# A change to a kernel

A Trainium2 kernel in Tile. Each change is traced through the code before it is run; then its result is given, and at the end why.

## The inputs

From the reference program:

~~~python
D_MODEL = 1024
BATCH = 1
SEQ = 512
DEPTH = 2
CHUNK = 64
EPS = 1e-6
NEG_INF = -1e30
N_BRANCH = 3
BR_WIDTH = 512
SGU_BLOCK = 128
SGU_GROUPS = 8
SGU_GROUP_DIM = BR_WIDTH // SGU_GROUPS
MLA_HEADS = 8
MLA_NOPE = 64
MLA_ROPE = 32
MLA_V = 64
MLA_QK = MLA_NOPE + MLA_ROPE
MLA_Q_RANK = 256
MLA_KV_RANK = 128
ROPE_BASE = 10000.0
Q_BLOCK = 128
CA_HEADS = 8
CA_HEAD_DIM = BR_WIDTH // CA_HEADS
LEFT_CHUNKS = 8
BAND = (LEFT_CHUNKS + 1) * CHUNK
REL_CLIP = 128
IN_WIDTHS = (BR_WIDTH, BR_WIDTH, BR_WIDTH,
             MLA_Q_RANK, MLA_KV_RANK, MLA_ROPE, BR_WIDTH,
             BR_WIDTH, BR_WIDTH, BR_WIDTH, BR_WIDTH,
             N_BRANCH * D_MODEL)
D_IN = sum(IN_WIDTHS)
kernel_name = "hybrid_sgu_mla_chunkattn_streaming"
_drawn_inputs = setup_inputs
def setup_inputs(seed: int = 0) -> dict:
    key = jax.random.key(seed)
    ks = jax.random.split(key, 16)
    f32 = jnp.float32
    L, D = DEPTH, D_MODEL
    nrm = lambda k, shape, s: jax.random.normal(k, shape, f32) * s
    return {
        "x": jax.random.normal(ks[0], (BATCH, SEQ, D), f32),
        "w_in": nrm(ks[1], (L, D, D_IN), D ** -0.5),
        "pre_g": 1.0 + nrm(ks[2], (L, D), 0.1),
        "post_g": 1.0 + nrm(ks[3], (L, D), 0.1),
        "sgu_ln_g": 1.0 + nrm(ks[4], (L, BR_WIDTH), 0.1),
        "sgu_ln_b": nrm(ks[5], (L, BR_WIDTH), 0.02),
        "sgu_w": nrm(ks[6], (L, SGU_GROUPS, SGU_BLOCK, SGU_BLOCK), SGU_BLOCK ** -0.5),
        "sgu_b": 1.0 + nrm(ks[7], (L, SGU_GROUPS, SGU_BLOCK), 0.1),
        "mla_q_norm_g": 1.0 + nrm(ks[8], (L, MLA_Q_RANK), 0.1),
        "mla_kv_norm_g": 1.0 + nrm(ks[9], (L, MLA_KV_RANK), 0.1),
        "mla_w_uq": nrm(ks[10], (L, MLA_Q_RANK, MLA_HEADS * MLA_QK), MLA_Q_RANK ** -0.5),
        "mla_w_ukv": nrm(ks[11], (L, MLA_KV_RANK, MLA_HEADS * (MLA_NOPE + MLA_V)), MLA_KV_RANK ** -0.5),
        "ca_rel_bias": nrm(ks[12], (L, CA_HEADS, 2 * REL_CLIP + 1), 0.5),
        "w_branch": nrm(ks[13], (L, N_BRANCH, BR_WIDTH, D), BR_WIDTH ** -0.5),
        "gate_b": nrm(ks[14], (L, N_BRANCH, D), 0.1),
        "w_out": nrm(ks[15], (L, D, D), D ** -0.5),
    }
def setup_inputs(seed=0):
    import zlib
    import numpy as np
    out = dict(_drawn_inputs(seed))
    spreads = {}
    factors = {'sgu_ln_b': 4.672, 'mla_q_norm_g': 4.733, 'mla_kv_norm_g': 2.946}
    for name, (base, spread) in spreads.items():
        noise = np.random.default_rng([zlib.crc32(name.encode()), seed]).standard_normal(out[name].shape)
        drawn = base * np.exp(spread * noise) if base else spread * noise
        out[name] = __import__('jax').numpy.asarray(drawn.astype(out[name].dtype))
    for name, factor in factors.items():
        out[name] = (out[name] * factor).astype(out[name].dtype)
    return out
~~~

## The kernel

This version passes the check below.

~~~python
from contextlib import ExitStack
import concourse.bass as bass
import concourse.tile as tile
from concourse import bass_utils, mybir
from concourse.masks import make_identity
from concourse._compat import with_exitstack
F32 = mybir.dt.float32
F32R = mybir.dt.float32r
AF = mybir.ActivationFunctionType
ALU = mybir.AluOpType
AX = mybir.AxisListType
PSUM = bass.MemoryType.PSUM
P = 128
L = 2
D = 1024
S = 512
KT = D // P
TB = S // P
BW = 512
BT = BW // P
H = 8
QK = 96
NOPE = 64
ROPE = 32
HALF = ROPE // 2
EPS = 1e-6
NEG = -1e30
PTS = 384
LAG = 3
RATES = ((8, 3.55), (18, 3.24), (26, 3.3), (32, 3.85), (35, 4.48), (40, 4.84), (99, 3.55))
def f32(ap):
    return ap.bitcast(F32)
@with_exitstack
def trunk_kernel(ctx, tc, x, wtm, wqd, wrv, wqk, wfm, wgate, wbr, wout,
                 cols, post_g, ln_g, ln_b, sgu_wt, rel, csnd, out):
    nc = tc.nc
    v_, s_, g_, t_ = nc.vector, nc.scalar, nc.gpsimd, nc.tensor
    cst = ctx.enter_context(tc.tile_pool(name="cst", bufs=1))
    wp = ctx.enter_context(tc.tile_pool(name="wp", bufs=4))
    wk = ctx.enter_context(tc.tile_pool(name="wk", bufs=1))
    sm = ctx.enter_context(tc.tile_pool(name="sm", bufs=4))
    cs = ctx.enter_context(tc.tile_pool(name="cs", bufs=1))
    psm = ctx.enter_context(tc.tile_pool(name="psm", bufs=3, space=PSUM))
    pss = ctx.enter_context(tc.tile_pool(name="pss", bufs=2, space=PSUM))
    pst = ctx.enter_context(tc.tile_pool(name="pst", bufs=2, space=PSUM))
    pso = ctx.enter_context(tc.tile_pool(name="pso", bufs=1, space=PSUM))
    dr = ctx.enter_context(tc.tile_pool(name="dr", bufs=1, space=bass.MemoryType.DRAM))
    A_h = cst.tile([P, KT, S], F32R, name="A_h")
    A_l = cst.tile([P, KT, S], F32R, name="A_l")
    mrg = cst.tile([P, KT, S], F32, name="mrg")
    YT = cst.tile([P, TB, BW], F32, name="YT")
    X = cst.tile([P, 2 * BT, S], F32R, name="X")
    QR = mrg[:, 5:7, :].rearrange("p a (c d) -> p (a c) d", d=256)
    krp = YT[:, :, 384:384 + ROPE]
    csn = YT[:, :, 416:448]
    cos, sin = csn[:, :, 0:HALF], csn[:, :, HALF:ROPE]
    vt = cst.tile([P, TB, 2 * BW], F32R, name="vt")
    PT_h = cst.tile([P, TB * PTS + P], F32R, name="PT_h")
    PT_l = cst.tile([P, TB * PTS + P], F32R, name="PT_l")
    x1 = dr.tile([S, D], F32, name="x1")
    ident = cs.tile([P, P], F32, name="ident")
    make_identity(nc, ident)
    mhalf = cs.tile([P, 1], F32, name="mhalf")
    g_.memset(mhalf, -0.5)
    ZB = 3 * PTS + 2 * P
    g_.memset(PT_h[:, ZB:ZB + P].bitcast(F32), 0.0)
    g_.memset(PT_l[:, ZB:ZB + P].bitcast(F32), 0.0)
    cnt = [0]
    def split_w(src_ap, cols, pool=True):
        return split_raw(load_raw(src_ap, cols), cols, pool)
    def load_raw(src_ap, cols):
        raw = wp.tile([P, 1024], F32, name="wraw", tag="wraw", bufs=3)
        nc.sync.dma_start(out=raw[:, :cols], in_=src_ap)
        return raw
    def after(ins, first):
        tc.add_manual_dep(ins.ins, first.ins.name,
                          mybir.DependencyInfo(mybir.DependencyClass.NoSync, mybir.DependencyReason.DATA),
                          reason="order in the queue")
    def split_raw(raw, cols, pool, first=None):
        hi = wp.tile([P, 1024], F32R, name="whi", tag="whi", bufs=4)
        lo = wp.tile([P, 1024], F32R, name="wlo", tag="wlo", bufs=4)
        s_.copy(out=hi[:, :cols], in_=raw[:, :cols])
        e = v_
        if pool:
            cnt[0] += 1
            e = g_ if cnt[0] % 2 == 0 else v_
        i = e.tensor_tensor(out=lo[:, :cols], in0=raw[:, :cols], in1=f32(hi[:, :cols]), op=ALU.subtract)
        if first is not None:
            after(i, first)
        return hi, lo
    def mm3(ps, lh, ll, rh, rl, start, stop):
        t_.matmul(out=ps, lhsT=lh, rhs=rh, start=start, stop=False)
        t_.matmul(out=ps, lhsT=lh, rhs=rl, start=False, stop=False)
        t_.matmul(out=ps, lhsT=ll, rhs=rh, start=False, stop=stop)
    def main():
        return psm.tile([P, S], F32, name="pm", tag="pm")
    def tpsum():
        return pst.tile([P, S], F32, name="pt", tag="pt")
    def small(tag, n, bufs=4):
        return sm.tile([P, n], F32, name=tag, tag=tag, bufs=bufs)
    def rstd_of(ssum, n):
        r = small("rs", 2)
        g_.tensor_scalar(out=r[:, 1:2], in0=ssum, scalar1=1.0 / n, scalar2=EPS, op0=ALU.mult, op1=ALU.add)
        g_.tensor_tensor(out=r[:, 0:1], in0=r[:, 1:2], in1=mhalf[:, 0:1], op=ALU.pow)
        return r
    def rstd_rows(ss):
        r = small("rs", 2)
        v_.scalar_tensor_tensor(out=r[:, 1:2], in0=ss[:, 0:1], scalar=EPS, in1=ss[:, 1:2], op0=ALU.add, op1=ALU.add)
        g_.tensor_tensor(out=r[:, 0:1], in0=r[:, 1:2], in1=mhalf[:, 0:1], op=ALU.pow)
        return r
    def x_rows(tb):
        return mrg[:, 2 * tb:2 * tb + 2, :]
    def qtile(nm):
        return wk.tile([P, S], F32R, name=nm, tag="qk", bufs=12)
    def bk_t(n):
        return wk.tile([P, n], F32, name="bk", tag="bk", bufs=2)
    def tmp_t():
        return wk.tile([P, S], F32, name="tmp", tag="tmp", bufs=3)
    def p_t(qb):
        return wk.tile([P, (qb + 1) * P], F32, name=f"pp{qb}", tag=f"pp{qb}", bufs=1)
    def norm_x(tb, c):
        xr = x_rows(tb)
        ss = small("ss", 2)
        j = tmp_t()
        for hf in range(2):
            s_.activation(out=j, in_=xr[:, hf, :], func=AF.Square, scale=D ** -0.5, accum_out=ss[:, hf:hf + 1])
        r = rstd_rows(ss)
        for hf in range(2):
            xs = tmp_t()
            i = v_.tensor_scalar(out=xs, in0=xr[:, hf, :], scalar1=r[:, 0:1], scalar2=None, op0=ALU.mult)
            pt = tpsum()
            for k in range(4):
                t_.transpose(pt[:, k * P:(k + 1) * P], xs[:, k * P:(k + 1) * P], ident)
            for k in range(4):
                d = hf * 4 + k
                sl = (slice(None), d, slice(tb * P, (tb + 1) * P))
                pg = c["pre"][:, d:d + 1]
                s_.activation(out=A_h[sl], in_=pt[:, k * P:(k + 1) * P], func=AF.Copy, scale=pg)
                v_.scalar_tensor_tensor(out=A_l[sl], in0=pt[:, k * P:(k + 1) * P], scalar=pg,
                                        in1=f32(A_h[sl]), op0=ALU.mult, op1=ALU.subtract)
        return i
    def load_consts(l):
        t = cs.tile([P, 4 * KT + H + 3], F32, name=f"col_{l}")
        nc.sync.dma_start(out=t, in_=cols[l])
        c = {"pre": t[:, 0:KT], "gb": t[:, KT:4 * KT], "sb": t[:, 4 * KT:4 * KT + H], "mg": t[:, 4 * KT + H:]}
        c["gbh"] = cs.tile([P, 3 * KT], F32, name=f"gbh_{l}")
        g_.tensor_scalar(out=c["gbh"], in0=c["gb"], scalar1=0.5, scalar2=None, op0=ALU.mult)
        return c
    def tm_unit(pieces, n, tb, c0=0, c1=None):
        c1 = n if c1 is None else c1
        ps = main()
        tbs = slice(tb * P, (tb + 1) * P)
        for j, (hi, lo) in enumerate(pieces):
            for kk in range(2):
                kt = 2 * j + kk
                cs = slice(kk * n + c0, kk * n + c1)
                mm3(ps[:, :c1 - c0], A_h[:, kt, tbs], A_l[:, kt, tbs], hi[:, cs], lo[:, cs], kt == 0, kt == KT - 1)
        return ps
    def fm_unit(src, done):
        hi, lo = split_w(src, 1024)
        ps = main()
        for kt in range(KT):
            mm3(ps, hi[:, kt * P:(kt + 1) * P], lo[:, kt * P:(kt + 1) * P],
                A_h[:, kt, :], A_l[:, kt, :], kt == 0, kt == KT - 1)
            if kt == KT // 2 - 1:
                yield 2.56
        done(ps)
        yield 2.56
    def split_ps(hi, lo, ps, scale=None):
        if scale is None:
            s_.copy(out=hi, in_=ps)
            v_.tensor_tensor(out=lo, in0=ps, in1=f32(hi), op=ALU.subtract)
        else:
            s_.activation(out=hi, in_=ps, func=AF.Copy, scale=scale)
            v_.scalar_tensor_tensor(out=lo, in0=ps, scalar=scale, in1=f32(hi), op0=ALU.mult, op1=ALU.subtract)
    def silu2(ps, long):
        th = tmp_t()
        s_.activation(out=th, in_=ps, func=AF.Tanh, scale=0.5)
        zs = wk.tile([P, S], F32, name="zs", tag="zs", bufs=2) if long else th
        v_.scalar_tensor_tensor(out=zs, in0=th, scalar=1.0, in1=ps, op0=ALU.add, op1=ALU.mult)
        return zs
    def yb_pair():
        return (wk.tile([P, S], F32R, name="ybh", tag="ybh", bufs=4),
                wk.tile([P, S], F32R, name="ybl", tag="ybl", bufs=4))
    def x_pair(k):
        return X[:, k, :], X[:, BT + k, :]
    def gate_units(l, c, i, ys, last):
        for m in range(KT):
            ths = []
            def tanh(ps):
                th = tmp_t()
                s_.activation(out=th, in_=ps, func=AF.Tanh, scale=0.5,
                              bias=c["gbh"][:, i * KT + m:i * KT + m + 1])
                ths.append(th)
            yield from fm_unit(wgate[l, i * KT + m], tanh)
            th = ths[0]
            bh, bl = split_w(wbr[l, i, m], BW)
            pb = main()
            for kt in range(BT):
                mm3(pb, bh[:, kt * P:(kt + 1) * P], bl[:, kt * P:(kt + 1) * P],
                    ys[kt][0], ys[kt][1], kt == 0, kt == BT - 1)
            if i == 0:
                v_.scalar_tensor_tensor(out=mrg[:, m, :], in0=th, scalar=1.0, in1=pb, op0=ALU.add, op1=ALU.mult)
            else:
                v_.scalar_tensor_tensor(out=th, in0=th, scalar=1.0, in1=pb, op0=ALU.add, op1=ALU.mult)
                e = v_ if last else g_
                e.tensor_tensor(out=mrg[:, m, :], in0=mrg[:, m, :], in1=th, op=ALU.add)
            yield 2.56
    def sgu_v(l):
        lng = wk.tile([P, S], F32, name="lng", tag="zs", bufs=2)
        lnb = wk.tile([P, S], F32, name="lnb", tag="zs", bufs=2)
        nc.sync.dma_start(out=lng, in_=ln_g[l:l + 1, :].broadcast_to([P, BW]))
        nc.sync.dma_start(out=lnb, in_=ln_b[l:l + 1, :].broadcast_to([P, BW]))
        pv = [split_w(wtm[l, 0, j], 1024, False) for j in range(4)]
        for tb in range(TB):
            ps = tm_unit(pv, BW, tb)
            st = small("bn", 10, 2)
            mv, r = st[:, 6:8], st[:, 9:10]
            v_.bn_stats(out=st[:, 0:6], in_=ps)
            v_.bn_aggr(out=mv, in_=st[:, 0:6])
            g_.tensor_scalar(out=st[:, 8:9], in0=mv[:, 1:2], scalar1=EPS, scalar2=None, op0=ALU.add)
            g_.tensor_tensor(out=r, in0=st[:, 8:9], in1=mhalf[:, 0:1], op=ALU.pow)
            vn = tmp_t()
            v_.scalar_tensor_tensor(out=vn, in0=ps, scalar=mv[:, 0:1], in1=lng, op0=ALU.subtract, op1=ALU.mult)
            v_.scalar_tensor_tensor(out=vn, in0=vn, scalar=r, in1=lnb, op0=ALU.mult, op1=ALU.add)
            hi, lo = x_pair(tb)
            s_.copy(out=hi, in_=vn)
            v_.tensor_tensor(out=lo, in0=vn, in1=f32(hi), op=ALU.subtract)
            yield 5.1
    def sgu_w(l):
        raw = wp.tile([P, 1024], F32, name="wraw", tag="wraw", bufs=3)
        nc.sync.dma_start(out=raw, in_=sgu_wt[l])
        g_.affine_select(out=raw.rearrange("p (g t) -> p g t", g=H), in_=raw.rearrange("p (g t) -> p g t", g=H),
                         pattern=[[0, H], [1, P]], compare_op=ALU.is_ge, fill=0.0, base=0, channel_multiplier=-1)
        wh, wl = PT_h[:, 0:1024], PT_l[:, 0:1024]
        s_.copy(out=wh, in_=raw)
        v_.tensor_tensor(out=wl, in0=raw, in1=f32(wh), op=ALU.subtract)
    def sgu_mix(l, c):
        wh, wl = PT_h[:, 0:1024], PT_l[:, 0:1024]
        for g in range(H):
            gs = slice(g * P, (g + 1) * P)
            cs = slice(g * 64, (g + 1) * 64)
            ps = pss.tile([P, S], F32, name="ps_s", tag="ps_s")
            po = ps[:, 0:TB * 64].rearrange("p (b c) -> p b c", b=TB)
            mm3(po, wh[:, gs], wl[:, gs], X[:, 0:BT, cs], X[:, BT:2 * BT, cs], True, True)
            s_.activation(out=mrg[:, 0:TB, cs], in_=po, func=AF.Identity, bias=c["sb"][:, g:g + 1])
            if g % 4 == 3:
                yield 1.3
    def sgu_u(l):
        pu = [split_w(wtm[l, 1, j], 1024, False) for j in range(4)]
        for tb in range(TB):
            ps = tm_unit(pu, BW, tb)
            v_.tensor_tensor(out=mrg[:, tb, :], in0=ps, in1=mrg[:, tb, :], op=ALU.mult)
            yield 5.1
    def sgu_zy(l, ys):
        pz = [split_w(wtm[l, 2, j], 1024, False) for j in range(4)]
        def turn(tb):
            pt = tpsum()
            for k in range(BT):
                t_.transpose(pt[:, k * P:(k + 1) * P], mrg[:, tb, k * P:(k + 1) * P], ident)
            tbs = slice(tb * P, (tb + 1) * P)
            split_ps(X[:, 0:BT, tbs], X[:, BT:2 * BT, tbs], pt.rearrange("p (k t) -> p k t", k=BT))
        for tb in range(TB):
            ps = tm_unit(pz, BW, tb)
            if tb > 0:
                turn(tb - 1)
            zs = silu2(ps, False)
            v_.tensor_tensor(out=mrg[:, tb, :], in0=mrg[:, tb, :], in1=zs, op=ALU.mult)
            yield 5.4
        ys += [x_pair(k) for k in range(BT)]
        turn(TB - 1)
        yield 0.4
    def ca_qk(l, kind, p, qk):
        a, b = qtile("qa"), qtile("qb")
        kl = (qtile("kl"), qtile("kl")) if kind else None
        qk[(kind, p)] = (a, b, kl)
        lo, hi = slice(0, 64), slice(64, 128)
        def done(ps):
            if kind == 0:
                for t, r, o in ((a, lo, hi), (b, hi, lo)):
                    s_.activation(out=t[r], in_=ps[r], func=AF.Copy, scale=0.125)
                    v_.scalar_tensor_tensor(out=t[o], in0=ps[r], scalar=0.125, in1=f32(t[r]),
                                            op0=ALU.mult, op1=ALU.subtract)
            else:
                for t, u, r, o in ((a, kl[0], lo, hi), (b, kl[1], hi, lo)):
                    s_.copy(out=t[r], in_=ps[r])
                    v_.tensor_tensor(out=u[r], in0=ps[r], in1=f32(t[r]), op=ALU.subtract)
                    s_.copy(out=t[o], in_=ps[r])
                    g_.tensor_copy(out=u[o], in_=u[r])
        yield from fm_unit(wfm[l, kind * 4 + p], done)
    def z_unit(l, kind, p, zd):
        def done(ps):
            zd[p] = silu2(ps, True)
        yield from fm_unit(wfm[l, kind * 4 + p], done)
    def norm_p(pp, n, se, rc):
        v_.reciprocal(out=rc, in_=se)
        v_.tensor_scalar(out=pp[:, :n], in0=pp[:, :n], scalar1=rc, scalar2=None, op0=ALU.mult)
    def turn_p(pp, qb):
        n = (qb + 1) * P
        pt = tpsum()
        for kb in range(qb + 1):
            t_.transpose(pt[:, kb * P:(kb + 1) * P], pp[:, kb * P:(kb + 1) * P], ident)
        src = pt[:, :n].rearrange("p (k q) -> p k q", k=qb + 1)
        def dst(T):
            b = T[:, qb * P:(qb + 1) * P]
            return bass.AP(b.tensor, b.offset, [list(b.ap[0]), [PTS, qb + 1], [1, P]])
        s_.copy(out=dst(PT_h), in_=src)
        v_.tensor_tensor(out=dst(PT_l), in0=src, in1=f32(dst(PT_h)), op=ALU.subtract)
    def av(h):
        po = pso.tile([P, S], F32, name="po", tag="po")
        for kb in range(TB):
            q0 = min(kb, 2) * P
            n = S - q0
            o = kb * PTS + q0
            lv = vt[:, kb, h * P:(h + 1) * P]
            t_.matmul(out=po[:, q0:], lhsT=lv, rhs=PT_h[:, o:o + n], start=kb == 0, stop=False)
            t_.matmul(out=po[:, q0:], lhsT=lv, rhs=PT_l[:, o:o + n], start=False, stop=kb == TB - 1)
        return po
    def add_halves(po, yo, j):
        tt = tmp_t()
        s_.copy(out=tt[0:64], in_=po[64:128])
        v_.tensor_tensor(out=yo[64 * j:64 * j + 64], in0=po[0:64], in1=tt[0:64], op=ALU.add)
    def finish_y(yo, zs, y, e):
        e.tensor_tensor(out=yo, in0=yo, in1=zs, op=ALU.mult)
        s_.copy(out=y[0], in_=yo)
        v_.tensor_tensor(out=y[1], in0=yo, in1=f32(y[0]), op=ALU.subtract)
        return y
    def split_v(tb, hs, ps_v, nh):
        dv = vt[:, tb, hs * P:(hs + nh) * P].rearrange("p (h s c) -> p h s c", s=2, c=64)
        s_.copy(out=dv[:, :, 0, :], in_=ps_v)
        v_.tensor_tensor(out=dv[:, :, 1, :], in0=ps_v, in1=f32(dv[:, :, 0, :]), op=ALU.subtract)
    def ca_v(l):
        pc = [split_w(wtm[l, 3, j], 1024, False) for j in range(4)]
        for tb in range(TB):
            ps = tm_unit(pc, BW, tb)
            split_v(tb, 0, ps.rearrange("p (h c) -> p h c", c=64), H)
            yield 5.1
    def ca_bias(l, h):
        bias = bk_t(S)
        nc.sync.dma_start(out=bias, in_=rel[l, h])
        g_.memset(bias[0:64, S - 64:S], NEG)
        return bias
    def ca_p(h, qb, q, k, bias):
        j = h % 2
        qs = slice(qb * P, (qb + 1) * P)
        n = (qb + 1) * P
        nn = max(n, 256)
        ps = pss.tile([P, S], F32, name="ps_s", tag="ps_s")
        t_.matmul(out=ps[:, :nn], lhsT=q[j][:, qs], rhs=k[j][:, :nn], start=True, stop=False)
        t_.matmul(out=ps[:, :nn], lhsT=q[j][:, qs], rhs=k[2][j][:, :nn], start=False, stop=True)
        pp = p_t(qb)
        st = small("st", 4)
        mx, nm, se = st[:, 0:1], st[:, 1:2], st[:, 2:3]
        v_.tensor_tensor_reduce(out=pp[:, :n], in0=ps[:, :n], in1=bias[:, S - n:S], scale=1.0, scalar=-3e38,
                                op0=ALU.add, op1=ALU.max, accum_out=mx)
        v_.tensor_scalar(out=nm, in0=mx, scalar1=-1.0, scalar2=None, op0=ALU.mult)
        s_.activation(out=pp[:, :n], in_=pp[:, :n], func=AF.Exp, bias=nm, accum_out=se)
        norm_p(pp, n, st[:, 2:3], st[:, 3:4])
        return pp
    def mla_p(h, qb, t, r, krs):
        a, b, kl = t
        qs = slice(qb * P, (qb + 1) * P)
        n = (qb + 1) * P
        nn = max(n, 256)
        ps = pss.tile([P, S], F32, name="ps_s", tag="ps_s")
        t_.matmul(out=ps[:, :nn], lhsT=a[:, qs], rhs=b[:, :nn], start=True, stop=False)
        t_.matmul(out=ps[:, :nn], lhsT=a[:, qs], rhs=kl[:, :nn], start=False, stop=False)
        t_.matmul(out=ps[:, :nn], lhsT=r[:, qs], rhs=krs[:, :nn], start=False, stop=True)
        v_.memset(ps[0:64, n - 64:n], NEG)
        st = small("st", 4)
        nm, se = st[:, 1:2], st[:, 2:3]
        v_.tensor_reduce(out=nm, in_=ps[:, :n], axis=AX.X, op=ALU.max, negate=True)
        pp = p_t(qb)
        s_.activation(out=pp[:, :n], in_=ps[:, :n], func=AF.Exp, bias=nm, accum_out=se)
        norm_p(pp, n, st[:, 2:3], st[:, 3:4])
        return pp
    def rope(e, x1_, x2_, cs, sn, view):
        ts = [tmp_t(), tmp_t()]
        tv = [view(ts[i // 2][:, (i % 2) * 256:(i % 2) * 256 + 256]) for i in range(4)]
        e.tensor_tensor(out=tv[0], in0=x1_, in1=cs, op=ALU.mult)
        e.tensor_tensor(out=tv[1], in0=x2_, in1=sn, op=ALU.mult)
        e.tensor_tensor(out=tv[2], in0=x1_, in1=sn, op=ALU.mult)
        e.tensor_tensor(out=tv[3], in0=x2_, in1=cs, op=ALU.mult)
        e.tensor_tensor(out=x1_, in0=tv[0], in1=tv[1], op=ALU.subtract)
        e.tensor_tensor(out=x2_, in0=tv[2], in1=tv[3], op=ALU.add)
    def mla_down(l, st, raws, first=None):
        pc = [split_raw(raws[j], 832, False, first) if j < len(raws) else split_w(wqd[l, j], 832, False) for j in range(4)]
        for tb in range(TB):
            ps = tm_unit(pc, 416, tb)
            ss = small("ss", 2)
            j = tmp_t()
            s_.activation(out=j[:, 0:256], in_=ps[:, 0:256], func=AF.Square, accum_out=ss[:, 0:1])
            s_.activation(out=j[:, 256:384], in_=ps[:, 256:384], func=AF.Square, accum_out=ss[:, 1:2])
            s_.copy(out=krp[:, tb, :], in_=ps[:, 384:416])
            rq = rstd_of(ss[:, 0:1], 256)
            rk = rstd_of(ss[:, 1:2], 128)
            v_.tensor_scalar(out=YT[:, tb, 0:256], in0=ps[:, 0:256], scalar1=rq[:, 0:1], scalar2=None, op0=ALU.mult)
            v_.tensor_scalar(out=YT[:, tb, 256:384], in0=ps[:, 256:384], scalar1=rk[:, 0:1], scalar2=None,
                             op0=ALU.mult)
            yield 4.2
        rope(g_, krp[:, :, 0:HALF], krp[:, :, HALF:ROPE], cos, sin,
             lambda t: t[:, 0:64].rearrange("p (a b) -> p a b", b=HALF))
    def mla_c(c, st):
        ct = []
        for k in range(3):
            pt = tpsum()
            for tb in range(TB):
                t_.transpose(pt[:, tb * P:(tb + 1) * P], YT[:, tb, k * P:(k + 1) * P], ident)
            y = yb_pair()
            mg = c["mg"][:, k:k + 1]
            s_.activation(out=y[0], in_=pt, func=AF.Copy, scale=mg)
            v_.scalar_tensor_tensor(out=y[1], in0=pt, scalar=mg, in1=f32(y[0]), op0=ALU.mult, op1=ALU.subtract)
            ct.append(y)
            yield 0.3
        st["ct"] = ct
    def mla_rope(l, st):
        ct = st["ct"]
        wh, wl = split_w(wrv[l], 1024, False)
        for tb in range(TB):
            tbs = slice(tb * P, (tb + 1) * P)
            ps = main()
            for kt in range(2):
                ks = slice(kt * 256, (kt + 1) * 256)
                mm3(ps[:, 0:256], ct[kt][0][:, tbs], ct[kt][1][:, tbs], wh[:, ks], wl[:, ks], kt == 0, kt == 1)
            s_.copy(out=QR[:, tb, :], in_=ps[:, 0:256])
            if tb % 2 == 1:
                yield 1.3
        qv = QR.rearrange("p t (h c) -> p t h c", c=ROPE)
        sh = [P, TB, 4, HALF]
        for hh in range(2):
            q4 = qv[:, :, hh * 4:hh * 4 + 4, :]
            rope(v_, q4[:, :, :, 0:HALF], q4[:, :, :, HALF:ROPE],
                 cos.unsqueeze(2).broadcast_to(sh), sin.unsqueeze(2).broadcast_to(sh),
                 lambda t: t.rearrange("p (a h b) -> p a h b", h=4, b=HALF))
        for tb in range(TB):
            ps = main()
            mm3(ps, ct[2][0][:, tb * P:(tb + 1) * P], ct[2][1][:, tb * P:(tb + 1) * P],
                wh[:, 512:1024], wl[:, 512:1024], True, True)
            split_v(tb, 0, ps.rearrange("p (h c) -> p h c", c=64), H)
            yield 0.64
        krs = wk.tile([P, S], F32R, name="krs", tag="bk", bufs=2)
        pt = tpsum()
        for tb in range(TB):
            t_.transpose(pt[0:ROPE, tb * P:(tb + 1) * P], krp[:, tb, :], ident)
        s_.copy(out=krs[0:32], in_=pt[0:32])
        v_.tensor_tensor(out=krs[64:96], in0=pt[0:32], in1=f32(krs[0:32]), op=ALU.subtract)
        s_.copy(out=krs[32:64], in_=pt[0:32])
        g_.tensor_copy(out=krs[96:128], in_=krs[64:96])
        st["krs"] = krs
        for hh in range(2):
            pt = tpsum()
            for tb in range(TB):
                t_.transpose(pt[:, tb * P:(tb + 1) * P], QR[:, tb, hh * P:(hh + 1) * P], ident)
            split_ps(YT[:, 2 * hh, :].bitcast(F32R), YT[:, 2 * hh + 1, :], pt, QK ** -0.5)
            yield 0.5
    def rope_stack(h, d):
        r = qtile("qr")
        hh, j = divmod(h, 4)
        rs = slice(j * 32, j * 32 + 32)
        v_.tensor_copy(out=r[0:32], in_=YT[rs, 2 * hh, :])
        s_.copy(out=r[32:64], in_=YT[rs, 2 * hh + 1, :])
        g_.tensor_copy(out=r[64:128], in_=r[0:64])
        d[h] = r
    def mla_heads(p, q, k, scale, d, rd):
        lo, hi = slice(0, 64), slice(64, 128)
        for h, r, o in ((0, lo, hi), (1, hi, lo)):
            a, b = qtile("qa"), qtile("ka")
            split_ps(a[r], a[o], q[r], scale)
            s_.copy(out=b[r], in_=k[r])
            s_.copy(out=b[o], in_=k[r])
            if h == 0:
                rope_stack(2 * p, rd)
            kl = qtile("kl")
            v_.tensor_tensor(out=kl[r], in0=k[r], in1=f32(b[r]), op=ALU.subtract)
            g_.tensor_copy(out=kl[o], in_=kl[r])
            d[2 * p + h] = (a, b, kl)
    def mla_pair(l, p, st, d, rd):
        ct = st["ct"]
        wh, wl = split_w(wqk[l, p], 384, False)
        ps = main()
        for kt in range(2):
            ks = slice(kt * P, (kt + 1) * P)
            mm3(ps, wh[:, ks], wl[:, ks], ct[kt][0], ct[kt][1], kt == 0, kt == 1)
        pk = main()
        mm3(pk, wh[:, 256:384], wl[:, 256:384], ct[2][0], ct[2][1], True, True)
        if p < 3:
            mla_heads(p, ps, pk, QK ** -0.5, d, rd)
        else:
            s_.activation(out=mrg[:, 5, :], in_=ps, func=AF.Copy, scale=QK ** -0.5)
            s_.copy(out=mrg[:, 6, :], in_=pk)
            del st["ct"]
        yield 1.92
    def run(gen):
        r = None
        for r in gen:
            pass
        return r
    def step(gen):
        return next(gen, None)
    raws = []
    for tb in range(TB):
        for hf in range(2):
            nc.sync.dma_start(out=x_rows(tb)[:, hf, :], in_=x[tb * P:(tb + 1) * P, hf * 512:(hf + 1) * 512])
        if tb == 0:
            cl = [load_consts(0)]
            raws += [load_raw(wqd[0, j], 832) for j in range(2)]
        if tb == 1:
            raws.append(load_raw(wqd[0, 2], 832))
    first = norm_x(0, cl[0])
    norm_x(1, cl[0])
    dgen = None
    for l in range(L):
        c = cl[l]
        qk, zc, zb, st = {}, {}, {}, {}
        ya, yc, yb = [], [], []
        if l == 0:
            dgen = mla_down(l, st, raws, first)
            del raws
            step(dgen)
            norm_x(2, c)
            norm_x(3, c)
            cl.append(load_consts(1))
        else:
            st = st1
        nc.sync.dma_start(out=csn, in_=csnd)
        run(dgen)
        sgu_w(l)
        vgen = sgu_v(l)
        step(vgen)
        run(mla_c(c, st))
        run(vgen)
        run(z_unit(l, 3, 0, zb))
        bq, br = {}, {}
        rgen = mla_rope(l, st)
        step(rgen)
        step(rgen)
        step(rgen)
        run(z_unit(l, 3, 1, zb))
        run(rgen)
        xgen = sgu_mix(l, c)
        step(xgen)
        run(mla_pair(l, 0, st, bq, br))
        run(xgen)
        ugen = sgu_u(l)
        step(ugen)
        step(ugen)
        rope_stack(1, br)
        ga = gate_units(l, c, 0, ya, False)
        gb = gate_units(l, c, 1, yb, False)
        gc = gate_units(l, c, 2, yc, True)
        def part(g, n, k=3):
            for _ in range(k * n):
                yield next(g)
        units = [(0, ugen), (3, mla_pair(l, 1, st, bq, br)), (0, sgu_zy(l, ya)),
                 (11, mla_pair(l, 2, st, bq, br)), (11, mla_pair(l, 3, st, bq, br)), (11, z_unit(l, 3, 2, zb)), (0, part(ga, 3)), (19, z_unit(l, 3, 3, zb)),
                 (0, part(ga, 2)), (26, part(ga, 1)), (27, ca_qk(l, 0, 0, qk)), (27, ca_qk(l, 1, 0, qk)),
                 (26, part(ga, 1)),
                 (31, ca_qk(l, 0, 1, qk)), (31, ca_qk(l, 1, 1, qk)), (35, ca_v(l)), (35, part(ga, 1)),
                 (35, z_unit(l, 2, 0, zc)), (39, ca_qk(l, 0, 2, qk)), (39, ca_qk(l, 1, 2, qk)), (35, part(gb, 2)),
                 (35, z_unit(l, 2, 1, zc)), (47, ca_qk(l, 0, 3, qk)), (47, ca_qk(l, 1, 3, qk)), (35, part(gb, 2)),
                 (43, z_unit(l, 2, 2, zc)), (35, part(gb, 2)), (51, z_unit(l, 2, 3, zc)), (35, part(gb, 2)),
                 (60, part(gc, 2, 1))]
        credit = 0.0
        pps, bias, yo = {}, {}, None
        NS = 16 * TB
        for i in range(NS + LAG + 1):
            h, qb = divmod(i, TB)
            if h < H:
                pps[i] = mla_p(h, qb, bq[h], br[h], st["krs"])
                if qb == TB - 1:
                    del bq[h], br[h]
            elif h < 2 * H:
                p = (h - H) // 2
                pps[i] = ca_p(h - H, qb, qk[(0, p)], qk[(1, p)], bias[h - H])
                if qb == TB - 1:
                    del bias[h - H]
                    if h % 2 == 1:
                        del qk[(0, p)], qk[(1, p)]
            if H <= h + 1 < 2 * H and qb == 1:
                bias[h + 1 - H] = ca_bias(l, h + 1 - H)
            if i == 20:
                mla_heads(3, mrg[:, 5, :], mrg[:, 6, :], None, bq, br)
            if i in (8, 16, 24):
                rope_stack(h + 1, br)
            ha, qa = divmod(i - LAG - 1, TB)
            if i > LAG and qa == TB - 1:
                p = (ha % H) // 2
                if ha % 2 == 0:
                    yo = wk.tile([P, S], F32, name="yo", tag="yo", bufs=1)
                add_halves(av(ha % H), yo, ha % 2)
                if ha % 2 == 1:
                    if ha < H:
                        yb.append(finish_y(yo, zb.pop(p), yb_pair(), g_))
                    else:
                        yc.append(finish_y(yo, zc.pop(p), x_pair(p), v_ if p == 3 else g_))
            if LAG <= i < NS + LAG:
                turn_p(pps.pop(i - LAG), (i - LAG) % TB)
            credit += next(r for n, r in RATES if i < n)
            while credit > 0 and units and units[0][0] <= i:
                t = next(units[0][1], None)
                if t is None:
                    units.pop(0)
                else:
                    credit -= t
        for u in units:
            run(u[1])
        run(gc)
        for m in range(KT):
            s_.activation(out=A_h[:, m, :], in_=mrg[:, m, :], func=AF.Copy, scale=0.25)
            v_.scalar_tensor_tensor(out=A_l[:, m, :], in0=mrg[:, m, :], scalar=0.25, in1=f32(A_h[:, m, :]),
                                    op0=ALU.mult, op1=ALU.subtract)
        pg = []
        for hf in range(2):
            t = bk_t(S)
            nc.sync.dma_start(out=t, in_=post_g[l:l + 1, hf * 512:(hf + 1) * 512].broadcast_to([P, 512]))
            pg.append(t)
        xsrc, xdst = (x, x1) if l == 0 else (x1, out)
        sss = []
        for tb in range(TB):
            nc.sync.dma_start(out=x_rows(tb), in_=xsrc[tb * P:(tb + 1) * P, :].rearrange("p (a b) -> p a b", a=2))
        for hf in range(2):
            po = [split_w(wout[l, hf, j], 1024, False) for j in range(4)]
            for tb in range(TB):
                parts = [(0, 256), (256, 512)] if (l, hf, tb) == (L - 1, 1, TB - 1) else [(0, 512)]
                if hf == 0:
                    sss.append(small("sso", 3))
                ss = sss[tb]
                o = YT[:, tb, :] if hf == 0 else tmp_t()
                for k, (c0, c1) in enumerate(parts):
                    ps = tm_unit(po, BW, tb, c0, c1)[:, :c1 - c0]
                    if hf == 1 and l < L - 1 and tb > 0:
                        norm_x(tb - 1, cl[l + 1])
                    s_.activation(out=tmp_t()[:, :c1 - c0], in_=ps, func=AF.Square, scale=D ** -0.5,
                                  accum_out=ss[:, hf + k:hf + k + 1])
                    v_.tensor_tensor(out=o[:, c0:c1], in0=ps, in1=pg[hf][:, c0:c1], op=ALU.mult)
                if hf == 0:
                    continue
                if len(parts) == 2:
                    v_.tensor_tensor(out=ss[:, 1:2], in0=ss[:, 1:2], in1=ss[:, 2:3], op=ALU.add)
                r = rstd_rows(ss)
                xr = x_rows(tb)
                for k, src in enumerate((YT[:, tb, :], o)):
                    v_.scalar_tensor_tensor(out=xr[:, k, :], in0=src, scalar=r[:, 0:1], in1=xr[:, k, :],
                                            op0=ALU.mult, op1=ALU.add)
                    nc.sync.dma_start(out=xdst[tb * P:(tb + 1) * P, k * 512:(k + 1) * 512], in_=xr[:, k, :])
        if l < L - 1:
            st1 = {}
            dgen = mla_down(l + 1, st1, [])
            step(dgen)
            norm_x(TB - 1, cl[l + 1])
_INS = ['x', 'wtm', 'wqd', 'wrv', 'wqk', 'wfm', 'wgate', 'wbr', 'wout', 'cols', 'post_g', 'ln_g', 'ln_b',
        'sgu_wt', 'rel', 'csnd']
_OUTS = [((512, 1024), 'float32')]
def _layout(i):
    import numpy as np
    x = np.asarray(i['x'])
    w = np.asarray(i['w_in'])
    def tm(a, n):
        K = a.shape[1]
        return a.reshape(L, K // 256, 2, P, n).transpose(0, 1, 3, 2, 4).reshape(L, K // 256, P, 2 * n)
    def fm(a):
        K, M = a.shape[1:]
        return a.reshape(L, K // P, P, M // P, P).transpose(0, 3, 2, 1, 4).reshape(L, M // P, P, K)
    r = {'x': x.reshape(S, D)}
    r['wtm'] = np.stack([tm(w[:, :, a:a + 512], 512) for a in (512, 0, 1024, 3488)], 1)
    r['wqd'] = tm(w[:, :, 1536:1952], 416)
    r['wfm'] = fm(np.concatenate([w[:, :, a:a + 512] for a in (2464, 2976, 4000, 1952)], 2))
    r['wgate'] = fm(w[:, :, 4512:])
    uq = np.asarray(i['mla_w_uq'])
    uq = np.asarray(i['mla_w_uq']).reshape(L, 2, P, H, QK).transpose(0, 2, 1, 3, 4)
    ukv = np.asarray(i['mla_w_ukv']).reshape(L, P, H, 2, 64)
    r['wrv'] = np.concatenate([uq[..., NOPE:].reshape(L, P, 512), ukv[:, :, :, 1].reshape(L, P, 512)], 2)
    r['wqk'] = np.concatenate([uq[..., :NOPE].reshape(L, P, 2, 4, P).transpose(0, 3, 1, 2, 4).reshape(L, 4, P, 256),
                               ukv[:, :, :, 0].reshape(L, P, 4, P).transpose(0, 2, 1, 3)], 3)
    wb = np.asarray(i['w_branch'])
    r['wbr'] = wb.reshape(L, 3, BT, P, KT, P).transpose(0, 1, 4, 3, 2, 5).reshape(L, 3, KT, P, BW)
    wo = np.asarray(i['w_out'])
    r['wout'] = np.stack([tm(wo[:, :, h * 512:(h + 1) * 512], 512) for h in range(2)], 1)
    def col(a):
        return a.reshape(L, -1, P).transpose(0, 2, 1)
    r['cols'] = np.concatenate([col(np.asarray(i['pre_g'])), col(np.asarray(i['gate_b']).reshape(L, 3 * D)),
                                np.asarray(i['sgu_b']).transpose(0, 2, 1), col(np.asarray(i['mla_q_norm_g'])),
                                col(np.asarray(i['mla_kv_norm_g']))], 2)
    r['post_g'] = np.asarray(i['post_g'])
    r['ln_g'] = np.asarray(i['sgu_ln_g'])
    r['ln_b'] = np.asarray(i['sgu_ln_b'])
    r['sgu_wt'] = np.asarray(i['sgu_w']).transpose(0, 3, 1, 2).reshape(L, P, H * P)
    d = 384 + np.arange(P)[:, None] - np.arange(S)[None, :]
    r['rel'] = np.asarray(i['ca_rel_bias'])[:, :, np.clip(d, -128, 128) + 128]
    inv = (np.float32(10000.0) ** (-np.arange(HALF, dtype=np.float32) / np.float32(HALF))).astype(np.float32)
    ang = np.arange(S, dtype=np.float32)[:, None] * inv[None, :]
    r['csnd'] = np.concatenate([f(ang).astype(np.float32).reshape(TB, P, HALF).transpose(1, 0, 2)
                                for f in (np.cos, np.sin)], 2)
    return r
def kernel(**inputs):
    import numpy as _np
    import concourse.bacc as _bacc
    import concourse.tile as _tile
    from concourse import mybir as _mybir
    from concourse.bass_utils import run_bass_kernel_spmd as _run
    lay = _layout(inputs)
    nc = _bacc.Bacc("TRN2", target_bir_lowering=False, num_devices=1)
    arrays, args = {}, []
    for name in _INS:
        a = _np.ascontiguousarray(lay[name])
        arrays[f"in_{name}_dram"] = a
        args.append(nc.dram_tensor(f"in_{name}_dram", a.shape, _mybir.dt.from_np(a.dtype), kind="ExternalInput").ap())
    for i, (shape, dtype) in enumerate(_OUTS):
        dt = _mybir.dt.from_np(_np.dtype(dtype))
        args.append(nc.dram_tensor(f"out_{i}_dram", shape, dt, kind="ExternalOutput").ap())
    with _tile.TileContext(nc) as tc:
        trunk_kernel(tc, *args)
    r = _run(nc, [arrays], core_ids=[0])
    return r.results[0]["out_0_dram"].reshape(1, S, D)
~~~

## The check

Each version is built for the chip and then run in the instruction-level simulator with its race detector on. The run must end, and the outputs must be finite and agree with the reference within bounds. A version can fail by a data race, a semaphore race, a deadlock, NaN or inf, wrong values, a read of memory that it has not written, or a refusal by the build. The simulator fills memory that was never written with NaN and refuses most reads of bytes that still belong to an earlier tile. Tile gives a tile its slot at its first write; tiles of one tag take their slots in the order in which the code first writes them, while other ready work may be reordered; a deadlock over slots is found when the kernel is built.

## Change 1, to the kernel above

~~~diff
--- before.py
+++ after.py
@@ -34,7 +34,21 @@
 def trunk_kernel(ctx, tc, x, wtm, wqd, wrv, wqk, wfm, wgate, wbr, wout,
                  cols, post_g, ln_g, ln_b, sgu_wt, rel, csnd, out):
     nc = tc.nc
-    v_, s_, g_, t_ = nc.vector, nc.scalar, nc.gpsimd, nc.tensor
+    strict = [False]
+    class Ordered:
+        def __init__(self, engine):
+            self.engine, self.last = engine, None
+        def __getattr__(self, name):
+            f = getattr(self.engine, name)
+            def call(*args, **kw):
+                i = f(*args, **kw)
+                if strict[0]:
+                    if self.last is not None:
+                        after(i, self.last)
+                    self.last = i
+                return i
+            return call
+    v_, s_, g_, t_ = [Ordered(e) for e in (nc.vector, nc.scalar, nc.gpsimd, nc.tensor)]
     cst = ctx.enter_context(tc.tile_pool(name="cst", bufs=1))
     wp = ctx.enter_context(tc.tile_pool(name="wp", bufs=4))
     wk = ctx.enter_context(tc.tile_pool(name="wk", bufs=1))
@@ -139,14 +153,47 @@
                 v_.scalar_tensor_tensor(out=A_l[sl], in0=pt[:, k * P:(k + 1) * P], scalar=pg,
                                         in1=f32(A_h[sl]), op0=ALU.mult, op1=ALU.subtract)
         return i
+    def pre_rows(c):
+        ts = []
+        for hf in range(2):
+            pt = tpsum()
+            for k in range(4):
+                t_.transpose(pt[:, k * P:(k + 1) * P],
+                             c["pre"][:, hf * 4 + k:hf * 4 + k + 1].broadcast_to([P, P]), ident)
+            ts.append(f_tile("pre"))
+            (v_.tensor_copy if hf == 0 else s_.copy)(out=ts[hf], in_=pt)
+        return ts
+    def f_tile(nm):
+        return wk.tile([P, S], F32, name=nm, tag="qk", bufs=12)
+    def row_squares(tb):
+        ss = small("ss", 2)
+        for hf in range(2):
+            s_.activation(out=f_tile("sq"), in_=x_rows(tb)[:, hf, :], func=AF.Square, scale=D ** -0.5,
+                          accum_out=ss[:, hf:hf + 1])
+        return ss
+    def row_scale(tb, r, pre):
+        xs = [f_tile("xs"), f_tile("xs")]
+        for hf in range(2):
+            v_.scalar_tensor_tensor(out=xs[hf], in0=x_rows(tb)[:, hf, :], scalar=r[:, 0:1], in1=pre[hf],
+                                    op0=ALU.mult, op1=ALU.mult)
+        return xs
+    def row_turn(tb, rows):
+        for hf, xs in enumerate(rows):
+            pt = tpsum()
+            for k in range(4):
+                t_.transpose(pt[:, k * P:(k + 1) * P], xs[:, k * P:(k + 1) * P], ident)
+            pv = pt.rearrange("p (k t) -> p k t", k=4)
+            sl = (slice(None), slice(hf * 4, hf * 4 + 4), slice(tb * P, (tb + 1) * P))
+            s_.copy(out=A_h[sl], in_=pv)
+            v_.tensor_tensor(out=A_l[sl], in0=pv, in1=f32(A_h[sl]), op=ALU.subtract)
     def load_consts(l):
         t = cs.tile([P, 4 * KT + H + 3], F32, name=f"col_{l}")
         nc.sync.dma_start(out=t, in_=cols[l])
         c = {"pre": t[:, 0:KT], "gb": t[:, KT:4 * KT], "sb": t[:, 4 * KT:4 * KT + H], "mg": t[:, 4 * KT + H:]}
         c["gbh"] = cs.tile([P, 3 * KT], F32, name=f"gbh_{l}")
-        g_.tensor_scalar(out=c["gbh"], in0=c["gb"], scalar1=0.5, scalar2=None, op0=ALU.mult)
+        c["op"] = g_.tensor_scalar(out=c["gbh"], in0=c["gb"], scalar1=0.5, scalar2=None, op0=ALU.mult)
         return c
-    def tm_unit(pieces, n, tb, c0=0, c1=None):
+    def tm_unit(pieces, n, tb, c0=0, c1=None, mid=None):
         c1 = n if c1 is None else c1
         ps = main()
         tbs = slice(tb * P, (tb + 1) * P)
@@ -155,6 +202,8 @@
                 kt = 2 * j + kk
                 cs = slice(kk * n + c0, kk * n + c1)
                 mm3(ps[:, :c1 - c0], A_h[:, kt, tbs], A_l[:, kt, tbs], hi[:, cs], lo[:, cs], kt == 0, kt == KT - 1)
+            if j == 1 and mid is not None:
+                mid()
         return ps
     def fm_unit(src, done):
         hi, lo = split_w(src, 1024)
@@ -206,6 +255,7 @@
                 e = v_ if last else g_
                 e.tensor_tensor(out=mrg[:, m, :], in0=mrg[:, m, :], in1=th, op=ALU.add)
             yield 2.56
+    last_v = [None]
     def sgu_v(l):
         lng = wk.tile([P, S], F32, name="lng", tag="zs", bufs=2)
         lnb = wk.tile([P, S], F32, name="lnb", tag="zs", bufs=2)
@@ -224,16 +274,18 @@
             v_.scalar_tensor_tensor(out=vn, in0=ps, scalar=mv[:, 0:1], in1=lng, op0=ALU.subtract, op1=ALU.mult)
             v_.scalar_tensor_tensor(out=vn, in0=vn, scalar=r, in1=lnb, op0=ALU.mult, op1=ALU.add)
             hi, lo = x_pair(tb)
-            s_.copy(out=hi, in_=vn)
+            last_v[0] = s_.copy(out=hi, in_=vn)
             v_.tensor_tensor(out=lo, in0=vn, in1=f32(hi), op=ALU.subtract)
             yield 5.1
     def sgu_w(l):
         raw = wp.tile([P, 1024], F32, name="wraw", tag="wraw", bufs=3)
         nc.sync.dma_start(out=raw, in_=sgu_wt[l])
-        g_.affine_select(out=raw.rearrange("p (g t) -> p g t", g=H), in_=raw.rearrange("p (g t) -> p g t", g=H),
+        i = g_.affine_select(out=raw.rearrange("p (g t) -> p g t", g=H), in_=raw.rearrange("p (g t) -> p g t", g=H),
                          pattern=[[0, H], [1, P]], compare_op=ALU.is_ge, fill=0.0, base=0, channel_multiplier=-1)
+        return raw, i
+    def sgu_w_split(raw):
         wh, wl = PT_h[:, 0:1024], PT_l[:, 0:1024]
-        s_.copy(out=wh, in_=raw)
+        after(s_.copy(out=wh, in_=raw), last_v[0])
         v_.tensor_tensor(out=wl, in0=raw, in1=f32(wh), op=ALU.subtract)
     def sgu_mix(l, c):
         wh, wl = PT_h[:, 0:1024], PT_l[:, 0:1024]
@@ -383,23 +435,72 @@
         e.tensor_tensor(out=tv[3], in0=x2_, in1=cs, op=ALU.mult)
         e.tensor_tensor(out=x1_, in0=tv[0], in1=tv[1], op=ALU.subtract)
         e.tensor_tensor(out=x2_, in0=tv[2], in1=tv[3], op=ALU.add)
-    def mla_down(l, st, raws, first=None):
-        pc = [split_raw(raws[j], 832, False, first) if j < len(raws) else split_w(wqd[l, j], 832, False) for j in range(4)]
-        for tb in range(TB):
-            ps = tm_unit(pc, 416, tb)
-            ss = small("ss", 2)
-            j = tmp_t()
-            s_.activation(out=j[:, 0:256], in_=ps[:, 0:256], func=AF.Square, accum_out=ss[:, 0:1])
-            s_.activation(out=j[:, 256:384], in_=ps[:, 256:384], func=AF.Square, accum_out=ss[:, 1:2])
-            s_.copy(out=krp[:, tb, :], in_=ps[:, 384:416])
-            rq = rstd_of(ss[:, 0:1], 256)
-            rk = rstd_of(ss[:, 1:2], 128)
-            v_.tensor_scalar(out=YT[:, tb, 0:256], in0=ps[:, 0:256], scalar1=rq[:, 0:1], scalar2=None, op0=ALU.mult)
-            v_.tensor_scalar(out=YT[:, tb, 256:384], in0=ps[:, 256:384], scalar1=rk[:, 0:1], scalar2=None,
-                             op0=ALU.mult)
-            yield 4.2
+    def down_out(tb, ps):
+        ss = small("ss", 2)
+        j = tmp_t()
+        s_.activation(out=j[:, 0:256], in_=ps[:, 0:256], func=AF.Square, accum_out=ss[:, 0:1])
+        s_.activation(out=j[:, 256:384], in_=ps[:, 256:384], func=AF.Square, accum_out=ss[:, 1:2])
+        s_.copy(out=krp[:, tb, :], in_=ps[:, 384:416])
+        rq = rstd_of(ss[:, 0:1], 256)
+        rk = rstd_of(ss[:, 1:2], 128)
+        v_.tensor_scalar(out=YT[:, tb, 0:256], in0=ps[:, 0:256], scalar1=rq[:, 0:1], scalar2=None, op0=ALU.mult)
+        v_.tensor_scalar(out=YT[:, tb, 256:384], in0=ps[:, 256:384], scalar1=rk[:, 0:1], scalar2=None,
+                         op0=ALU.mult)
+    def down_rope():
         rope(g_, krp[:, :, 0:HALF], krp[:, :, HALF:ROPE], cos, sin,
              lambda t: t[:, 0:64].rearrange("p (a b) -> p a b", b=HALF))
+    def mla_down(l, st):
+        pc = [split_w(wqd[l, j], 832, False) for j in range(4)]
+        for tb in range(TB):
+            down_out(tb, tm_unit(pc, 416, tb))
+            yield 4.2
+        down_rope()
+    def split_first(raw):
+        hi = wp.tile([P, 1024], F32R, name="whi", tag="whi", bufs=4)
+        lo = wp.tile([P, 1024], F32R, name="wlo", tag="wlo", bufs=4)
+        for t, c0, n in raw:
+            s_.copy(out=hi[:, c0:c0 + n], in_=t[:, :n])
+        def rest():
+            for t, c0, n in raw:
+                cs = slice(c0, c0 + n)
+                v_.tensor_tensor(out=lo[:, cs], in0=t[:, :n], in1=f32(hi[:, cs]), op=ALU.subtract)
+        return (hi, lo), rest
+    def first_down(c, raws):
+        strict[0] = True
+        ss = row_squares(0)
+        r = rstd_rows(ss)
+        pre = pre_rows(c)
+        xs = row_scale(0, r, pre)
+        pc, rest = [], []
+        for j in range(4):
+            if j == 3:
+                ss = row_squares(1)
+            w, f = split_first(raws[j])
+            pc.append(w)
+            if j < 3:
+                f()
+            if j == 0:
+                row_turn(0, xs)
+        r = rstd_rows(ss)
+        f()
+        xs = row_scale(1, r, pre)
+        ss = row_squares(2)
+        r = rstd_rows(ss)
+        ps = tm_unit(pc, 416, 0)
+        row_turn(1, xs)
+        xs = row_scale(2, r, pre)
+        down_out(0, ps)
+        ss = row_squares(3)
+        r = rstd_rows(ss)
+        xs3 = row_scale(3, r, pre)
+        ps = tm_unit(pc, 416, 1, mid=lambda: row_turn(2, xs))
+        down_out(1, ps)
+        ps = tm_unit(pc, 416, 2, mid=lambda: row_turn(3, xs3))
+        down_out(2, ps)
+        ps = tm_unit(pc, 416, 3)
+        strict[0] = False
+        down_out(3, ps)
+        down_rope()
     def mla_c(c, st):
         ct = []
         for k in range(3):
@@ -503,32 +604,35 @@
             nc.sync.dma_start(out=x_rows(tb)[:, hf, :], in_=x[tb * P:(tb + 1) * P, hf * 512:(hf + 1) * 512])
         if tb == 0:
             cl = [load_consts(0)]
-            raws += [load_raw(wqd[0, j], 832) for j in range(2)]
+            raws += [[(load_raw(wqd[0, j], 832), 0, 832)] for j in range(2)]
         if tb == 1:
-            raws.append(load_raw(wqd[0, 2], 832))
-    first = norm_x(0, cl[0])
-    norm_x(1, cl[0])
+            raws.append([(load_raw(wqd[0, 2], 832), 0, 832)])
+            raws.append([(bk_t(S), k * 416, 416) for k in range(2)])
+            for t, c0, n in raws[3]:
+                nc.sync.dma_start(out=t[:, :n], in_=wqd[0, 3, :, c0:c0 + n])
     dgen = None
     for l in range(L):
         c = cl[l]
         qk, zc, zb, st = {}, {}, {}, {}
         ya, yc, yb = [], [], []
         if l == 0:
-            dgen = mla_down(l, st, raws, first)
+            first_down(c, raws)
             del raws
-            step(dgen)
-            norm_x(2, c)
-            norm_x(3, c)
-            cl.append(load_consts(1))
         else:
             st = st1
         nc.sync.dma_start(out=csn, in_=csnd)
-        run(dgen)
-        sgu_w(l)
+        if l > 0:
+            run(dgen)
+        sw, op = sgu_w(l)
         vgen = sgu_v(l)
         step(vgen)
         run(mla_c(c, st))
+        step(vgen)
+        sgu_w_split(sw)
         run(vgen)
+        if l == 0:
+            cl.append(load_consts(1))
+            after(cl[1]["op"], op)
         run(z_unit(l, 3, 0, zb))
         bq, br = {}, {}
         rgen = mla_rope(l, st)
@@ -645,7 +749,7 @@
                     nc.sync.dma_start(out=xdst[tb * P:(tb + 1) * P, k * 512:(k + 1) * 512], in_=xr[:, k, :])
         if l < L - 1:
             st1 = {}
-            dgen = mla_down(l + 1, st1, [])
+            dgen = mla_down(l + 1, st1)
             step(dgen)
             norm_x(TB - 1, cl[l + 1])
 _INS = ['x', 'wtm', 'wqd', 'wrv', 'wqk', 'wfm', 'wgate', 'wbr', 'wout', 'cols', 'post_g', 'ln_g', 'ln_b',
~~~

### Trace

1. Hunks in order.
- `Ordered` wraps the four engines and chains each engine's instructions with NoSync edges while `strict[0]` is set.
- New helpers `pre_rows`, `f_tile` (tag "qk", 12 slots), `row_squares`, `row_scale`, `row_turn`: tags "pt", "ss", writes to `A_h`, `A_l`.
- `load_consts` keeps its GpSimd instruction as `c["op"]`; `tm_unit` gains a `mid` callback after piece 1.
- `sgu_v` records `last_v`; `sgu_w` is cut in two, and its "wraw" tile lives until `sgu_w_split`.
- `mla_down` is cut into `down_out` and `down_rope`; `split_first` and `first_down` are new ("whi", "wlo", "pm", `krp`, `cos`, `sin`).
- Prologue: the fourth `wqd` piece loads into two "bk" tiles.
- Layer loop: `first_down(c, raws)` replaces the layer-0 generator; `run(dgen)` only for `l > 0`; `load_consts(1)` moves later.
- Tail: `mla_down(l + 1, st1)` takes its new signature.

2. `pre_rows`, the first new instructions. The transpose input is a column of `col_0` with a free step of 0, `broadcast_to([P, P])`, in SBUF, float32, start partition 0. Whether TensorE accepts a step-0 operand: the Trainium skill does not say, so this stays open. If accepted, in[p, j] = pre[p, d] and `pt[j, k*P + p]` = pre_g[d*128 + p] with d = hf*4 + k. Each `ts[hf]` row is then pre_g[hf*512 : hf*512+512], matching `x_rows(tb)[:, hf, :]`. The source is written by the DMA in `load_consts(0)`, traced in the prologue. The two copies read different "pt" tiles, one on VectorE and one on ScalarE.

3. `row_scale` and `row_turn`. xs = x · rstd · pre, both tensor inputs in SBUF from partition 0. `pv` is [128, 4, 128]; `A_h[sl]` is [128, 4, 128] with d = hf*4 .. hf*4+3 and token columns tb*128 onward. Block k of `pt` is the transpose of `xs[:, k*P:(k+1)*P]`, so feature block hf*4+k lands at index hf*4+k. The subtract has one PSUM input, `pv`. Values agree with `norm_x` up to rounding.

4. Is every `A` block written before `tm_unit` reads it? `row_turn(0)` comes at j = 0, before `tm_unit(pc, 416, 0)`. `row_turn(1)` precedes `tm_unit(.., 1)`. `row_turn(2)` runs in the `mid` of block 1, whose matmuls read only columns 128:256, and `row_turn(3)` in the `mid` of block 2. The `mid` transposes write "pt" tiles of `pst`, a different pool from the open accumulation in "pm", so no written-bits are cleared under the group.

5. Slots in `first_down`. Tag "qk": sq×2 (0), pre×2, xs×2, sq×2 (1), xs×2, sq×2 (2) make 12; tile 13 is xs of block 2. The sq tiles have no reader and are released after their write, so slots are free although the two pre tiles live to `row_scale(3)`. "whi"/"wlo": four of four, read through block 3. "wraw": three of three, the fourth piece in the two "bk" slots, with `t[:, :416]` loaded and `t[:, :n]` read, n = 416. The closure `f()` after the loop is the one of j = 3 and fills `lo[:, 0:832]`. The strict edges all point from later-traced to earlier-traced instructions on one engine, and each reused slot's readers are traced earlier, so no cycle shows.

6. "wraw" around `sgu_w`. Order of first writes: sw, then pv0..pv3 in `sgu_v`. sw now holds one of three slots until `sgu_w_split`. pv0 and pv1 take the other two; pv2 needs pv0's slot, released by its own split, which needs only a "whi"/"wlo" slot freed by the down matmuls. pv3 likewise follows pv1. `last_v[0]` at the split is the copy of block 1 of `sgu_v`, which depends on pv0..3 and not on sw. No cycle, given allocation from a free pool. `after(cl[1]["op"], op)` points back to the earlier `affine_select`, and `cl[1]` exists before the output stage uses `cl[l + 1]`.

7. The moved read of `cos` and `sin`. `csn = YT[:, :, 416:448]`, with `cos, sin = csn[:, :, 0:HALF], csn[:, :, HALF:ROPE]`. The only writer of the tables is `nc.sync.dma_start(out=csn, in_=csnd)` in the layer loop. In the passing code the order for l = 0 was `step(dgen)` (block 0 only), the `csn` DMA, then `run(dgen)`, which traced blocks 1 to 3 and the `rope(g_, ...)` call. The DMA therefore came before the rope.

8. The new order for l = 0: `first_down(c, raws)` runs whole and ends with `down_out(3, ps)` and `down_rope()`; only after it returns comes the `csn` DMA. Who writes YT columns 416:448 before that? The prologue writes `mrg`, `col_0`, "wraw" and "bk" tiles. `down_out` writes `YT[:, tb, 0:256]`, `YT[:, tb, 256:384]` and `krp`, which is columns 384:416. Nothing reaches 416:448. The first rope line, `e.tensor_tensor(out=tv[0], in0=x1_, in1=cs, op=ALU.mult)`, reads `cos` = `YT[:, 0:4, 416:432]`, and the next reads `sin` = 432:448.

9. Can scheduling rescue it? Dependencies follow trace order: the rope reads are traced first, so the DMA is a write after those reads and waits for them. Every schedule has the rope reading unwritten bytes. `YT` is a fresh tile of `cst` that has had other columns written, and these bytes held no earlier tile, so the refusal for bytes of an earlier tile has nothing to catch; the bytes carry the NaN fill.

10. Following the NaN. tv[0..3] are NaN for all 4 × 16 values per partition; the last two rope lines write NaN into both halves of `krp`. `mla_rope` transposes `krp[:, tb, :]` into `krs`, and `mla_p` adds `lhsT=r[:, qs], rhs=krs[:, :nn]` into every score, starting with head 0, qb = 0. `pp`, `av`, `yb`, `mrg`, `A_h` and `x1` become NaN, and layer 1 starts from those rows. The query rope in `mla_rope` comes after the DMA and reads good tables, which does not repair the keys.

11. Layer 1: `step(dgen)` at the tail does block 0, then the `csn` DMA, then `run(dgen)` with `down_rope()`. There the DMA precedes the read.

12. Weighing. The step-0 transpose of step 2 would be met earliest, at build, but it is only a possibility. Slot and ordering checks closed. The read of `cos` and `sin` before their DMA in layer 0 is certain on every schedule. Its cause is a read of never-written memory, but the simulator fills such memory with NaN and these bytes belong to no earlier tile, so the expected first sign is NaN in the rope temporaries and then in the output; a flagged unwritten read is the second most likely report.

Verdict before the run: it produces NaN or inf (chance of passing: 2 in 100).

### Result

The version read memory that it had not written, or went out of bounds.

~~~text
RuntimeError: Attempt to read data for sbuf tensor YT_87 (id: 9) accessed memory that's uninitialized
~~~

## Trying a fix

Steps 8 and 9 found this fault. `YT_87` is the tile `YT`, likely with a suffix added by Tile. The uninitialized bytes are `cos` and `sin`, columns 416:448, read by `down_rope()` at layer 0 before `nc.sync.dma_start(out=csn, in_=csnd)` is traced.

~~~diff
--- before.py
+++ after.py
@@ -616,4 +616,5 @@
         qk, zc, zb, st = {}, {}, {}, {}
         ya, yc, yb = [], [], []
+        nc.sync.dma_start(out=csn, in_=csnd)
         if l == 0:
             first_down(c, raws)
@@ -621,5 +622,4 @@
         else:
             st = st1
-        nc.sync.dma_start(out=csn, in_=csnd)
         if l > 0:
             run(dgen)
~~~

The table DMA is now traced before `first_down`, so the layer-0 rope depends on it. It writes only columns 416:448, which `down_out` leaves alone, and needs no new slot. Layer 1 keeps its order, since `st = st1` issues nothing. The rope also reads all four blocks of `krp`, so the earlier part has likely run. The remaining risk is a fault after the rope, such as in the moved `sgu_w_split`, whose ordering looks sound. Chance of passing: 92 in 100.

The patched version passed the check.

The pass confirms that issuing the table load before `first_down` cures the fault; the patched version was not run on a chip. The patch adds no more order than the rope's reads need and keeps every hunk of the change, giving up only the load's place after `first_down`. A DMA traced inside `first_down`, before `down_rope()`, is another place. The unchanged hunks passed together; no run tested one alone.

## Why change 1 failed

The rule that decides the report comes from the message: the simulator stops at a `tensor_tensor` read of never-written SBUF bytes, even inside a partly written tile, before any NaN spreads. Before the change, issuing the rope inside `run(dgen)`, after the DMA, protected it.

A chip would be harmed too (not run): the layer-0 rope keys in `krp` would be multiplied by leftover SBUF bytes.

The trace in hindsight. The failure and its cause were forecast rightly, the first sign wrongly: the trace expected NaN, and the run stopped at the read. Steps 7 and 8 found the cause. Step 9 is right that every schedule has the rope reading unwritten bytes, but wrong to leave the read to "the NaN fill": it weighed only the refusal for bytes of an earlier tile. Step 12 is false in "the expected first sign is NaN"; the flagged unwritten read that it ranked second is what came. Step 10's NaN path was not run. The step-0 transpose left open in step 2 was accepted by the build and stands in the patched version, which passed; it was not run on a chip. Step 6 assumed allocation from a free pool; the build found no slot deadlock. Step 5's count of 12 holds.

To carry over. When a change moves a read or the write that feeds it, as when a generator that was stepped around a load becomes one straight call, list every view that the moved code reads and check that the write filling each view is still issued before the read. Expect a `tensor_tensor` read of never-written SBUF bytes, in a partly written tile too, to be refused at the read, not to surface later as NaN.
